# A change to a kernel

A Trainium2 kernel in Tile for eight cores. Each change is traced through the code before it is run; then its result is given, and at the end why.

## The inputs

From the reference program:

~~~python
D_MODEL = 1024
BATCH = 1
SEQ = 512
DEPTH = 2
N_MIXERS = 2
N_SSM_LAYERS = (DEPTH + 1) // 2
N_ATTN_LAYERS = DEPTH // 2
N_SUB = 3
D_FF = 2816
SSM_EXPAND = 2
D_INNER = SSM_EXPAND * D_MODEL
SSM_HEADDIM = 64
SSM_HEADS = D_INNER // SSM_HEADDIM
SSM_GROUPS = 4
SSM_STATE = 128
CONV_WIDTH = 3
CHUNK = 128
CONV_CH = D_INNER + 2 * SSM_GROUPS * SSM_STATE
SSM_IN = D_INNER + CONV_CH + 2 * SSM_HEADS
DA_HEADS = 8
DA_HEAD_DIM = 64
DA_V_DIM = 2 * DA_HEAD_DIM
DA_QK = DA_HEADS * 2 * DA_HEAD_DIM
DA_QKV = 2 * DA_QK + DA_HEADS * DA_V_DIM
Q_BLOCK = 128
ALPHA = (2 * DEPTH) ** 0.25
BETA = (8 * DEPTH) ** -0.25
LN_EPS = 1e-5
kernel_name = "hybrid_ssd_diffattn_macaron_deepnorm_adaln"
_drawn_inputs = setup_float32
def setup_float32(seed: int = 0) -> dict:
    key = jax.random.key(0)
    ks = jax.random.split(key, 24)
    f32 = jnp.float32
    nrm = lambda k, s, sc: jax.random.normal(k, s, f32) * sc
    NS, NA, H = N_SSM_LAYERS, N_ATTN_LAYERS, SSM_HEADS
    dt0 = jnp.exp(jax.random.uniform(ks[12], (NS, 2, H), f32) * (math.log(0.1) - math.log(0.001)) + math.log(0.001))
    return {
        "x": nrm(ks[0], (BATCH, SEQ, D_MODEL), 1.0),
        "c": nrm(ks[1], (BATCH, D_MODEL), 1.0),
        "ada_w": nrm(ks[2], (DEPTH, D_MODEL, N_SUB * 3 * D_MODEL), 0.1 * D_MODEL ** -0.5),
        "ada_b": nrm(ks[3], (DEPTH, N_SUB * 3 * D_MODEL), 0.01),
        "ln_g": 1.0 + nrm(ks[4], (DEPTH, N_SUB, D_MODEL), 0.01),
        "ln_b": nrm(ks[5], (DEPTH, N_SUB, D_MODEL), 0.01),
        "ffn_w_gate": nrm(ks[6], (DEPTH, 2, D_MODEL, D_FF), D_MODEL ** -0.5),
        "ffn_w_up": nrm(ks[7], (DEPTH, 2, D_MODEL, D_FF), D_MODEL ** -0.5),
        "ffn_w_down": nrm(ks[8], (DEPTH, 2, D_FF, D_MODEL), BETA * D_FF ** -0.5),
        "ssm_w_in": nrm(ks[9], (NS, D_MODEL, SSM_IN), D_MODEL ** -0.5),
        "ssm_conv_w": nrm(ks[10], (NS, CONV_WIDTH, CONV_CH), CONV_WIDTH ** -0.5),
        "ssm_conv_b": nrm(ks[11], (NS, CONV_CH), 0.01),
        "ssm_dt_bias": dt0 + jnp.log(-jnp.expm1(-dt0)),
        "ssm_a_log": jnp.log(jax.random.uniform(ks[13], (NS, 2, H), f32, 1.0, 16.0)),
        "ssm_d": 1.0 + nrm(ks[14], (NS, H), 0.01),
        "ssm_norm_g": 1.0 + nrm(ks[15], (NS, D_INNER), 0.01),
        "ssm_w_out": nrm(ks[16], (NS, D_INNER, D_MODEL), BETA * D_INNER ** -0.5),
        "attn_w_qkv": nrm(ks[17], (NA, D_MODEL, DA_QKV), D_MODEL ** -0.5),
        "attn_lambda": nrm(ks[18], (NA, 4, DA_HEAD_DIM), 0.1),
        "attn_subln_g": 1.0 + nrm(ks[19], (NA, DA_V_DIM), 0.01),
        "attn_w_out": nrm(ks[20], (NA, DA_HEADS * DA_V_DIM, D_MODEL), BETA * (DA_HEADS * DA_V_DIM) ** -0.5),
    }
def setup_float32(seed=0):
    import zlib
    import numpy as np
    out = dict(_drawn_inputs(seed))
    spreads = {}
    factors = {'ada_b': 4.031, 'ssm_conv_b': 8.0, 'ssm_d': 8.0, 'ssm_norm_g': 8.0, 'attn_subln_g': 8.0}
    for name, (base, spread) in spreads.items():
        noise = np.random.default_rng([zlib.crc32(name.encode()), seed]).standard_normal(out[name].shape)
        drawn = base * np.exp(spread * noise) if base else spread * noise
        out[name] = __import__('jax').numpy.asarray(drawn.astype(out[name].dtype))
    for name, factor in factors.items():
        out[name] = (out[name] * factor).astype(out[name].dtype)
    return out
def setup_inputs():
    return {k: jnp.asarray(v).astype(jnp.bfloat16) for k, v in setup_float32(0).items()}
~~~

## The kernel

This version passes the check below. Parts that the changes do not touch are left out, as marked.

~~~python
import math
import numpy as np
import ml_dtypes
from concourse import mybir
import concourse.bass as bass
BF = mybir.dt.bfloat16
F32 = mybir.dt.float32
ACT = mybir.ActivationFunctionType
ALU = mybir.AluOpType
AX = mybir.AxisListType
A8 = ("core_a", "core_b", "hbm")
GROUPS = [list(range(8))]
NSUB = 6
ALPHA = 4.0 ** 0.25
EPS = 1e-5
LAM_INIT = 0.8 - 0.6 * math.exp(-0.3)
def input_shard_spec():
    return {
        "c": (None, A8),
        "ada_w": (None, A8, None),
        "ffn_w_gate": (None, None, None, A8),
        "ffn_w_up": (None, None, None, A8),
# ... lines 23 to 30 left out
def kernel(tc, ins, outs):
    nc = tc.nc
    from contextlib import ExitStack
    with ExitStack() as es:
        ET = mybir.EngineType
        es.enter_context(tc.manual_schedule(engines={ET.PE, ET.Activation, ET.DVE, ET.Pool, ET.SP}))
        Kernel(tc, nc, ins, outs, es).build()
def weave(order, **gens):
    for name in order:
        next(gens[name], None)
    for g in gens.values():
        for _ in g:
            pass
class Kernel:
    def __init__(self, tc, nc, ins, outs, es):
        self.tc, self.nc, self.ins, self.outs = tc, nc, ins, outs
        self.const = es.enter_context(tc.sbuf_pool(name="const", bufs=1))
        self.wp = es.enter_context(tc.sbuf_pool(name="wp", bufs=1))
        self.ex = es.enter_context(tc.sbuf_pool(name="ex", bufs=1))
        self.wk = es.enter_context(tc.sbuf_pool(name="wk", bufs=1))
        self.sm = es.enter_context(tc.sbuf_pool(name="sm", bufs=4))
        self.ps = es.enter_context(tc.psum_pool(name="ps", bufs=1))
    def psum(self, tag, shape, dt=F32):
        return self.ps.tile(shape, dt, name="ps_" + tag, tag=tag, bufs={"mm": 3, "y": 3}.get(tag, 1))
    def ld(self, out, in_):
        ins = self.nc.sync.dma_start(out=out, in_=in_)
        if self.gate_ins is not None:
            info = mybir.DependencyInfo(mybir.DependencyClass.Sync, mybir.DependencyReason.DATA)
            self.tc.add_manual_dep(ins.ins, self.gate_ins.ins.name, info, reason="paced load")
        return ins
    def mark(self, ins):
        self.gate_ins = ins
    def next_loads(self, n):
        for _ in range(min(n, len(self.pend))):
            self.pend.pop(0)()
    def loads_first(self):
# ... lines 67 to 69 left out
        self.cT = const.tile([128, 1], BF, name="cT")
        ld(self.cT[:], ins["c"][:, :].rearrange("a p -> p a"))
        nc.scalar.preload_act_table_set("silu_and_others")
        self.aw = [wp.tile([128, 9216], BF, name="aw%d" % l, tag="aw") for l in range(2)]
        ld(self.aw[0][:, 0:2048], ins["ada_w"][0, :, 0:2048])
        self.xin = self.early.tile([128, 4, 1024], BF, name="xin")
# ... lines 76 to 83 left out
        self.cst = const.tile([128, 384], BF, name="cst")
        nc.scalar.dma_start(out=self.cst[:], in_=ctab[:, :])
        self.rows = [const.tile([128, 128], BF, name="rows%d" % r) for r in range(3)]
# ... lines 87 to 89 left out
        for l in range(2):
            for f in range(2):
                self.W[l, f] = (
                    wp.tile([128, 8, 352], BF, name="wg%d%d" % (l, f), tag="wg%d" % f),
                    wp.tile([128, 8, 352], BF, name="wu%d%d" % (l, f), tag="wu%d" % f),
                    wp.tile([128, 3, 1024], BF, name="wd%d%d" % (l, f), tag="wd%d" % f),
                )
    def load_ffn(self, l, f, part, ks=slice(0, 8)):
        ins, ld = self.ins, self.ld
        wg, wu, wd = self.W[l, f]
        if part < 2:
            w, n = ((wg, "ffn_w_gate"), (wu, "ffn_w_up"))[part]
            ld(w[:, ks], ins[n][l, f].rearrange("(k p) f -> p k f", p=128)[:, ks])
        else:
            ld(wd[:, 0:2, :], ins["ffn_w_down"][l, f, 0:256, :].rearrange("(k p) f -> p k f", p=128))
            ld(wd[0:96, 2, :], ins["ffn_w_down"][l, f, 256:352, :])
    def load_early(self):
        self.load_ffn(0, 0, 0, slice(0, 4))
    def load_aw(self, l, c0, c1):
        self.ld(self.aw[l][:, c0:c1], self.ins["ada_w"][l, :, c0:c1])
    def load_small(self, part):
        nc, ins, const, ld, pid = self.nc, self.ins, self.const, self.ld, self.pid
        R = self.rows[2]
# ... lines 113 to 127 left out
        else:
            self.dtb = const.tile([128, 8], BF, name="dtb")
            ld(self.dtb[:], ins["ssm_dt_bias"][0].flatten().partition_broadcast(128))
            self.alog = const.tile([128, 8], BF, name="alog")
            ld(self.alog[:], ins["ssm_a_log"][0].flatten().partition_broadcast(128))
            self.dsk = const.tile([128, 4], BF, name="dsk")
            ld(self.dsk[:], ins["ssm_d"][0].partition_broadcast(128))
            ld(self.rows[1][0:72, :], ins["ada_b"][1].rearrange("(b p) -> b p", p=128))
    def load_attn_small(self):
        nc, ins, const, ld, pid = self.nc, self.ins, self.const, self.ld, self.pid
        stab = nc.inline_tensor(np.array([[-(2.0 ** -(h + 1)) * 8.0] for h in range(8)], np.float32), name="stab")
        self.lamt = const.tile([128, 4, 64], BF, name="lamt")
        ld(self.lamt[:], ins["attn_lambda"][0].flatten().partition_broadcast(128).rearrange("p (a d) -> p a d", a=4))
        self.slope = const.tile([128, 1], F32, name="slope")
        ld(self.slope[:], stab[bass.ds(pid, 1), 0].partition_broadcast(128))
    def load_ssm(self):
# ... lines 144 to 147 left out
        self.wx = wp.tile([128, 8, 256], BF, name="wx")
        self.wz = wp.tile([128, 8, 256], BF, name="wz")
        self.wB = wp.tile([128, 8, 128], BF, name="wB")
        self.wC = wp.tile([128, 8, 128], BF, name="wC")
        self.wdt = wp.tile([128, 8, 64], BF, name="wdt")
        self.wso = wp.tile([128, 2, 1024], BF, name="wso")
# ... lines 154 to 160 left out
    def load_wso(self):
        self.ld(self.wso[:], self.ins["ssm_w_out"][0].rearrange("(k p) f -> p k f", p=128))
    def load_attn(self, part):
        wq, pid = self.ins["attn_w_qkv"], self.pid
        if part == 0:
            self.wqkv = [self.wp.tile([128, 8, 128], BF, name="wqkv%d" % j) for j in range(3)]
        if part < 3:
            self.ld(self.wqkv[part][:], wq[0, :, bass.ds(pid * 128 + 1024 * part, 128)].rearrange("(k p) f -> p k f", p=128))
        else:
            self.wao = self.wp.tile([128, 1024], BF, name="wao")
            self.ld(self.wao[:], self.ins["attn_w_out"][0])
    def consts(self):
        nc, const = self.nc, self.const
        self.ident = self.cst[:, 0:128]
        self.triF = self.cst[:, 128:256]
        self.triB = self.cst[:, 256:384]
        self.ones = const.tile([128, 128], BF, name="ones")
        nc.vector.memset(self.ones[:], 1.0)
        self.keep = const.tile([128, 512], BF, name="keep")
        nc.vector.memset(self.keep[:], 1.0)
        self.avg = const.tile([128, 128], BF, name="avg")
        nc.vector.memset(self.avg[:], 1.0 / 1024)
        self.chl = const.tile([128, 2], BF, name="chl")
        cf = const.tile([128, 1], F32, name="cf")
# ... lines 185 to 188 left out
        self.mods = [const.tile([128, 72], F32, name="mods%d" % l) for l in range(2)]
    def warm(self, n, tag="t"):
        p = self.psum(tag, [128, 512])
        for _ in range(n):
            self.nc.tensor.matmul(p[:], self.ones[:], self.keep[:], start=True, stop=True)
    def row_vec(self, r):
        nc = self.nc
        n = (72, 72, 115)[r]
        p = self.psum("t", [128, 128], BF)
        nc.tensor.transpose(p[:, 0:n], self.rows[r][0:n, :], self.cst[0:n, 0:n])
        v = self.const.tile([128, n], F32, name="vec%d" % r)
        nc.vector.tensor_copy(v[:], p[:, 0:n])
        self.vec[r] = v
    def ada(self, l, b0, b1, step=100, tag="t"):
# ... lines 203 to 209 left out
        part = self.const.tile([128, n], F32, name="part%d_%d" % (l, b0))
        self.last_part = nc.vector.tensor_reduce(out=part[:], in_=p[:, 0:n, :], axis=AX.X, op=ALU.add)
        allp = self.const.tile([128, 8, n], F32, name="allp%d_%d" % (l, b0))
        self.allgather(allp, part, "M")
        yield
        red = self.const.tile([128, n], F32, name="red%d_%d" % (l, b0))
        nc.vector.tensor_reduce(out=red[:], in_=allp[:].rearrange("p r b -> p b r"), axis=AX.X, op=ALU.add)
        nc.vector.tensor_tensor(out=self.mods[l][:, b0:b1], in0=red[:], in1=self.vec[l][:, b0:b1], op=ALU.add)
    def modvec(self, j, i):
        l, s = divmod(j, 3)
        return self.mods[l][:, (s * 3 + i) * 8 : (s * 3 + i + 1) * 8]
    def gate_vec(self, j):
        g = self.const.tile([128, 8], F32, name="gate%d" % j)
        f = 1.0 if j % 3 == 1 else 0.5
        self.nc.vector.tensor_scalar(out=g[:], in0=self.modvec(j, 2), scalar1=1.0, scalar2=f, op0=ALU.add, op1=ALU.mult)
        return g
    def ln_vecs(self, j):
# ... lines 227 to 231 left out
        s = const.tile([128, 8], F32, name="s%d" % j)
        t = const.tile([128, 8], F32, name="t%d" % j)
        m1 = const.tile([128, 8], F32, name="m1%d" % j)
        gA = const.tile([128, 8], F32, name="gA%d" % j)
        bA = const.tile([128, 8], F32, name="bA%d" % j)
# ... lines 237 to 244 left out
    def allgather(self, dst, src, stream):
        tc = self.tc
        with tc.collective(replica_groups=GROUPS, shared_outs=[dst[:]], sems=1, stream=stream) as cc:
            inc = cc.remote_dma_broadcast_einops(dst[:], src[:], remote_sem=cc.sems[0], repeat="R p f -> S p R f")
            cc.wait_inc(cc.sems[0], inc, acquire=[dst[:]])
    def alltoall(self, dst, src, stream):
        tc = self.tc
        with tc.collective(replica_groups=GROUPS, shared_outs=[dst[:]], sems=1, stream=stream) as cc:
            inc = cc.remote_dma_broadcast_einops(dst[:], src[:], remote_sem=cc.sems[0], rearrange="R p S f -> S p R f")
            cc.wait_inc(cc.sems[0], inc, acquire=[dst[:]])
    def first_input(self):
# ... lines 256 to 265 left out
        xown = self.early.tile([64, 1024], BF, name="xown")
# ... lines 267 to 271 left out
        u0 = self.early.tile([128, 8, 512], BF, name="u0")
        def flip(h, tag):
            banks = []
            for q in range(2):
                p = self.psum(tag, [128, 4, 256], BF)
                for k in range(4):
                    for cc in range(2):
                        nc.tensor.transpose(p[:, k, cc * 128 : (cc + 1) * 128], self.xin[:, 2 * h + cc, (4 * q + k) * 128 : (4 * q + k + 1) * 128], self.ident)
                banks.append(p)
            return banks
        def modulated(h, banks):
            for k in range(4):
                for q in range(2):
                    kk = 4 * q + k
                    o, i = u0[:, kk, h * 256 : (h + 1) * 256], banks[q][:, k, :]
                    if q and k:
                        nc.scalar.activation(o, i, ACT.Identity, bias=self.modvec(0, 0)[:, kk : kk + 1], scale=s[:, kk : kk + 1])
                    else:
                        nc.vector.tensor_scalar(out=o, in0=i, scalar1=s[:, kk : kk + 1], scalar2=self.modvec(0, 0)[:, kk : kk + 1], op0=ALU.mult, op1=ALU.add)
# ... lines 291 to 295 left out
        s = self.const.tile([128, 8], F32, name="s_in")
        nc.vector.tensor_scalar(out=s[:], in0=self.modvec(0, 1), scalar1=1.0, scalar2=None, op0=ALU.add)
        modulated(0, banks)
        def rest():
            modulated(1, flip(1, "y"))
            yield
            p = self.psum("t", [128, 8, 64], BF)
            for k in range(8):
                nc.tensor.transpose(p[:, k, :], xown[:, k * 128 : (k + 1) * 128], self.cst[0:64, 0:64])
            for h in range(2):
                xa = self.wk.tile([128, 8, 32], F32, name="xa%d" % h)
                nc.vector.tensor_scalar(out=xa[:], in0=p[:, :, 32 * h : 32 * h + 32], scalar1=ALPHA, scalar2=None, op0=ALU.mult)
                self.res[h] = xa
            yield
        self.res = [None, None]
        return [lambda k, h=h: u0[:, k, h * 256 : (h + 1) * 256] for h in range(2)], rest()
    def rsqrt(self, v, n):
        nc = self.nc
        I32 = mybir.dt.int32
        y = self.sm.tile([128, n], F32, name="rs_y%d" % n)
        t = self.sm.tile([128, n], F32, name="rs_t%d" % n)
# ... lines 317 to 326 left out
    def all_of(self, root):
        for y in root:
            pass
        return y
    def send(self, h, src):
        rec = self.ex.tile([128, 8, 256], BF, name="rec%d" % h)
        self.alltoall(rec, src, "AB"[h])
        self.rec[h] = rec
    def norm_half(self, j, h, vecs, peer=None):
# ... lines 336 to 341 left out
        zf = self.wk.tile([128, 8, 32], F32, name="zf%d" % h)
        nc.vector.tensor_tensor(out=flat(zf), in0=z[:], in1=flat(self.res[h]), op=ALU.add)
        zz = self.wk.tile([128, 2, 256], BF, name="zz%d" % h)
# ... lines 345 to 354 left out
        mean = self.sm.tile([128, 32], F32, name="mean")
        nc.vector.tensor_scalar(out=mean[:], in0=st[:, 0, :], scalar1=0.375, scalar2=None, op0=ALU.mult)
        m2 = self.sm.tile([128, 32], F32, name="m2")
        nc.vector.scalar_tensor_tensor(out=m2[:], in0=mean[:], scalar=64.0 / 9, in1=mean[:], op0=ALU.mult, op1=ALU.mult)
        var = self.sm.tile([128, 32], F32, name="var")
# ... lines 360 to 362 left out
        xc = self.wk.tile([128, 8, 32], F32, name="xc%d" % h)
        nc.vector.scalar_tensor_tensor(out=xc[:], in0=zf[:], scalar=0.375, in1=bt(mean[:]), op0=ALU.mult, op1=ALU.subtract)
        next(root)
        um = self.wk.tile([128, 8, 32], F32, name="um%d" % h)
# ... lines 367 to 384 left out
        if not last:
            u = self.ex.tile([128, 256], BF, name="u%d" % h)
            nc.vector.tensor_tensor(out=u[:].rearrange("p (a b) -> p a b", a=8), in0=um[:], in1=bf(t[:]), op=ALU.add)
            xa = self.wk.tile([128, 8, 32], F32, name="xa%d" % h)
            uT = self.ex.tile([128, 8, 256], BF, name="uT%d" % h)
# ... lines 390 to 399 left out
    def finish(self, h, um, y, bias):
        nc, tc = self.nc, self.tc
        xb = self.wk.tile([128, 8, 32], BF, name="xb%d" % h)
        xo = self.wk.tile([32, 1024], BF, name="xout%d" % h)
# ... lines 404 to 417 left out
        xg = self.wp.tile([32, 2, 8, 512], BF, name="xg%d" % h, tag="aw")
# ... lines 419 to 425 left out
    def project_out(self, h, mats, gate, dve=(1, 3), loads=0, send=True):
        nc = self.nc
        src = self.ex.tile([128, 8, 256], BF, name="src%d" % h)
        M = len(mats)
        tags = ["y", "y", "mm" if M == 2 else "y", "mm"]
        banks = [self.psum(tags[fp], [128, 2, 256]) for fp in range(4 if M == 3 else 2)]
        def mms(p, fp, ns):
            for e in range(2):
                for n in ns:
                    lt, r = mats[n]
                    nc.tensor.matmul(p[:, e, :], lt(fp * 2 + e), r, start=e == 0 and n == 0, stop=n == M - 1, skip_group_check=True)
        if M == 3:
            for fp in range(4):
                mms(banks[fp], fp, (0, 1))
        g = gate()
        for fp in range(4):
            if fp == len(banks):
                banks.append(self.psum(tags[fp], [128, 2, 256]))
            p = banks[fp]
            mms(p, fp, (2,) if M == 3 else range(M))
            if fp in dve:
                o = src[:, :, fp * 64 : fp * 64 + 64].rearrange("p s (e t) -> p e s t", e=2)
                i = nc.vector.tensor_tensor(out=o, in0=p[:].rearrange("p e (s t) -> p e s t", t=32),
                                            in1=g[:, 2 * fp : 2 * fp + 2].unsqueeze(2).unsqueeze(3).to_broadcast([128, 2, 8, 32]), op=ALU.mult)
                if fp == 3 and loads:
                    self.mark(i)
            else:
                for e in range(2):
                    fb = fp * 2 + e
                    nc.scalar.activation(src[:, :, fb * 32 : (fb + 1) * 32], p[:, e, :].rearrange("p (s t) -> p s t", t=32), ACT.Copy, scale=g[:, fb : fb + 1])
            if fp == 3:
                self.src = src
                if send:
                    self.send(h, src)
                self.next_loads(loads)
            yield
    def ffn_half(self, j, h, gate):
# ... lines 463 to 465 left out
        hT = self.wk.tile([128, 3, 256], BF, name="hT%d" % h)
        u = self.u[h]
        N = (128, 128, 96)
        p = {}
        def mms(hb, e, ks=range(8)):
            n = N[hb]
            if e == 0 and ks[0] == 0:
                p[hb] = self.psum("mm", [128, 2, 256])
            w = (wg, wu)[e]
            for k in ks:
                nc.tensor.matmul(p[hb][:n, e, :], w[:, k, hb * 128 : hb * 128 + n], u(k), start=k == 0, stop=k == 7)
        def act(hb):
            n = N[hb]
            sg = self.wk.tile([128, 256], F32, name="sg", bufs=3)
            nc.scalar.activation(sg[:n], p[hb][:n, 0, :], ACT.Silu)
            nc.vector.tensor_tensor(out=hT[:n, hb, :], in0=sg[:n], in1=p[hb][:n, 1, :], op=ALU.mult)
# ... lines 482 to 504 left out
        yield from self.project_out(h, mats, gate, loads={(0, 1): 2, (2, 0): 3, (2, 1): 2, (3, 0): 2}.get((j, h), 0))
    def ssm_setup(self, part):
        nc, const = self.nc, self.const
        V = self.vec[2]
        pl = nc.gpsimd
        if part == 0:
            self.cdiag = const.tile([128, 4, 3, 128], BF, name="cdiag")
# ... lines 512 to 515 left out
        if part == 0:
            self.nw = const.tile([128, 2], F32, name="nw")
            pl.tensor_scalar(out=self.nw[:], in0=V[:, 96:98], scalar1=0.375, scalar2=None, op0=ALU.mult)
            self.dcol = const.tile([128, 2], F32, name="dcol")
# ... lines 520 to 522 left out
            self.id8 = const.tile([8, 8], F32, name="id8")
            pl.tensor_copy(self.id8[:], self.cst[0:8, 0:8])
            self.dtbf = const.tile([128, 8], F32, name="dtbf")
            pl.tensor_copy(self.dtbf[:], self.dtb[:])
            self.wdo = const.tile([128, 8, 2, 4], BF, name="wdo")
            pl.tensor_copy(self.wdo[:], self.wdt[:].rearrange("p k (d h) -> p k d h", d=2)[:, :, :, bass.ds(self.pid * 4, 4)])
        else:
            self.ddiag = const.tile([128, 2, 128], BF, name="ddiag")
            for b in range(2):
                nc.scalar.activation(self.ddiag[:, b, :], self.ident, ACT.Copy, scale=self.dcol[:, b : b + 1])
    def ssm_alloc(self):
        nc, mx = self.nc, self.mx
        self.S = S = {}
        S["raw"] = mx.tile([128, 4, 514], BF, name="raw")
        S["zs"] = mx.tile([128, 2, 512], BF, name="zs")
        S["xc"] = mx.tile([128, 4, 512], BF, name="xc")
        S["yz"] = mx.tile([128, 2, 512], F32, name="yz")
        S["sq"] = mx.tile([128, 2, 512], BF, name="sq")
        S["yn"] = mx.tile([128, 2, 512], BF, name="yn")
        S["Bt"] = mx.tile([128, 4, 128], BF, name="Bt")
        for n in ("dt", "ncs", "wdec", "dtot"):
            S[n] = [mx.tile([128, 2, 8], F32, name="%s%d" % (n, h)) for h in range(2)]
        for n in ("ah", "al"):
            S[n] = [mx.tile([128, 2, 8], BF, name="%s%d" % (n, h)) for h in range(2)]
# ... lines 547 to 549 left out
        self.Aneg = self.const.tile([128, 8], F32, name="Aneg")
# ... lines 551 to 554 left out
    def ssm_proj(self, h, w, b, out):
        for k in range(8):
            self.nc.tensor.matmul(out, w[:, k, b * 128 : (b + 1) * 128], self.u[h](k), start=k == 0, stop=k == 7)
    def ssm_dt(self, h):
        nc = self.nc
        u = self.u[h]
        pd = self.psum("mm", [8, 256])
        for k in range(8):
            nc.tensor.matmul(pd[:], self.wdo[:, k, :, :].rearrange("p d h -> p (d h)"), u(k), start=k == 0, stop=k == 7)
        dsb = self.mwk.tile([8, 256], F32, name="dsb")
        self.S["dsb", h] = dsb
        return nc.vector.tensor_copy(dsb[:], pd[:])
    def ssm_softplus(self, h, between=lambda: None):
        nc, S = self.nc, self.S
        dsb = S["dsb", h]
        pt = self.psum("t", [128, 2, 8])
        for cc in range(2):
            nc.tensor.transpose(pt[:, cc, :], dsb[:, cc * 128 : (cc + 1) * 128], self.id8[:])
        f32t = lambda n: self.mwk.tile([128, 2, 8], F32, name=n)
# ... lines 574 to 585 left out
    def ssm_cumsum(self, h):
        nc, S = self.nc, self.S
# ... lines 588 to 590 left out
        for d in range(2):
            o = cs[:, 0, :, 4 * d : 4 * d + 4]
            nc.tensor.matmul(o, tri[d], ah[:, :, 4 * d : 4 * d + 4], start=True, stop=False)
            nc.tensor.matmul(o, tri[d], al[:, :, 4 * d : 4 * d + 4], start=False, stop=True)
        nc.tensor.matmul(cs[:, 1], self.ones[:], ah[:], start=True, stop=False)
        nc.tensor.matmul(cs[:, 1], self.ones[:], al[:], start=False, stop=True)
        ncs, wdec, dtot = S["ncs"][h], S["wdec"][h], S["dtot"][h]
        nc.vector.tensor_scalar(out=ncs[:], in0=cs[:, 0], scalar1=-1.0, scalar2=None, op0=ALU.mult)
        nc.vector.tensor_tensor(out=wdec[:], in0=cs[:, 1], in1=ncs[:], op=ALU.add)
        nc.scalar.activation(wdec[:], wdec[:], ACT.Exp)
        nc.scalar.activation(dtot[:], cs[:, 1], ACT.Exp)
# ... lines 602 to 604 left out
    def ssm_masks(self, h, c2s=(0, 1)):
        nc, S = self.nc, self.S
        tri = (self.triF, self.triB)
        for c2 in c2s:
            m = [self.mwk.tile([128, 4, 128], BF, name="M%d" % d) if d else self.mx.tile([128, 4, 128], BF, name="M%d_%d" % (h, c2)) for d in range(2)]
            for d in range(2):
                i = nc.gpsimd.tensor_tensor(out=m[d][:], in0=tri[d].unsqueeze(1).to_broadcast([128, 4, 128]),
                                        in1=S["dt"][h][:, c2, 4 * d : 4 * d + 4].unsqueeze(2).to_broadcast([128, 4, 128]), op=ALU.mult)
            nc.gpsimd.tensor_tensor(out=m[0][:], in0=m[0][:], in1=m[1][:], op=ALU.add)
            S["M"][2 * h + c2] = m[0]
            if (h, c2) == (0, 0):
                self.mark(i)
                self.next_loads(7)
    def ssm_xbc(self, h, i, p):
        self.nc.scalar.copy(self.S["raw"][:, i : i + 2, 1 + h * 256 : 257 + h * 256], p[:])
    def ssm_conv(self, h, blocks=(2, 3, 0, 1)):
        nc, S = self.nc, self.S
        V = self.vec[2]
        lo, hi = ((0, 255), (255, 512))[h]
        for i in blocks:
            p = self.psum("mm", [128, 257])
            for jj in range(3):
                nc.tensor.matmul(p[:, 0 : hi - lo], self.cdiag[:, i, jj, :], S["raw"][:, i, lo + jj : hi + jj], start=jj == 0, stop=jj == 2)
            nc.scalar.activation(S["xc"][:, i, lo:hi], p[:, 0 : hi - lo], ACT.Silu, bias=V[:, 110 + i : 111 + i])
    def ssm_z_mm(self, h):
        pz = self.psum("mm", [128, 2, 256])
        for b in range(2):
            self.ssm_proj(h, self.wz, b, pz[:, b, :])
        return pz
    def ssm_z_act(self, h, pz):
        self.nc.scalar.activation(self.S["zs"][:, :, h * 256 : (h + 1) * 256], pz[:], ACT.Silu)
    def ssm_z(self, h):
        self.ssm_z_act(h, self.ssm_z_mm(h))
    def ssm_decay(self, cc, tag="mm"):
        nc, S = self.nc, self.S
        h, c2 = divmod(cc, 2)
        tri = (self.triF, self.triB)
        bc = []
        for d in range(2):
            p = self.psum(tag, [128, 4, 128])
            for hh in range(4):
                for n, v in enumerate((S["ah"][h], S["al"][h])):
                    nc.tensor.matmul(p[:, hh, :], v[:, c2, 4 * d + hh : 4 * d + hh + 1].to_broadcast([128, 128]), tri[d], start=n == 0, stop=n == 1)
            bc.append(p)
        S["bc", cc] = bc
    def ssm_t0(self, cc):
        S = self.S
        h, c2 = divmod(cc, 2)
        S[cc, "t1"] = t1 = self.mwk.tile([128, 4, 128], F32, name="t1")
        for hh in range(4):
            self.nc.scalar.activation(t1[:, hh, :], S["bc", cc][0][:, hh, :], ACT.Identity, bias=S["ncs"][h][:, c2, hh : hh + 1])
    def ssm_t1(self, cc):
        nc, S = self.nc, self.S
        h, c2 = divmod(cc, 2)
        bc, ncs = S["bc", cc], S["ncs"][h]
        if (cc, "t1") not in S:
            self.ssm_t0(cc)
        t1 = S[cc, "t1"]
        for hh in range(4):
            nc.vector.scalar_tensor_tensor(out=t1[:, hh, :], in0=bc[1][:, hh, :], scalar=ncs[:, c2, 4 + hh : 5 + hh], in1=t1[:, hh, :], op0=ALU.add, op1=ALU.min)
        S["t1", cc] = t1
    def ssm_exp(self, cc, parts=("ec", "E"), ds=(0, 1)):
        nc, S = self.nc, self.S
        if "ec" in parts:
            for d in ds:
                if (d, cc) in ((0, 0), (1, 3)):
                    continue
                ec = self.mx.tile([128, 4, 128], BF, name="ec%d_%d" % (d, cc))
                nc.scalar.activation(ec[:], S["bc", cc][d][:], ACT.Exp)
                S["ec"][d, cc] = ec
        if "E" in parts:
            E = self.mx.tile([128, 4, 128], BF, name="E%d" % cc)
            nc.scalar.activation(E[:], S["t1", cc][:], ACT.Exp)
            S["E"][cc] = E
    def ssm_em(self, cc):
        self.S["W"][cc] = self.S["E"][cc]
        self.nc.vector.tensor_tensor(out=self.S["E"][cc][:], in0=self.S["E"][cc][:], in1=self.S["M"][cc][:], op=ALU.mult)
    def ssm_tokens(self, cc):
        nc, S = self.nc, self.S
        sl = slice(cc * 128, (cc + 1) * 128)
        p = self.psum("mm", [128, 384], BF)
        for i in (2, 0, 1):
            nc.tensor.transpose(p[:, i * 128 : (i + 1) * 128], S["xc"][:, i, sl], self.ident)
        S["xt"][cc] = xt = self.mx.tile([128, 3, 128], BF, name="xt%d" % cc)
        if cc == 2:
            nc.vector.tensor_copy(xt[:].rearrange("p a b -> p (a b)"), p[:])
        else:
            nc.scalar.copy(xt[:].rearrange("p a b -> p (a b)"), p[:])
    def ssm_wdecs(self):
        nc, S = self.nc, self.S
        f = lambda t, cc: S[t][cc // 2][:, cc % 2, 0:4]
        b = lambda t, cc: S[t][cc // 2][:, cc % 2, 4:8]
        wv = S["wv"]
        wv.update({(0, 1, 2): f("wdec", 1), (0, 2, 3): f("wdec", 2),
                        (1, 3, 2): b("wdec", 3), (1, 2, 1): b("wdec", 2), (1, 1, 0): b("wdec", 1)})
        for d, cc, to in ((1, 3, 1), (1, 2, 0), (1, 3, 0), (0, 0, 2), (0, 1, 3), (0, 0, 3)):
            v = self.mx.tile([128, 4], F32, name="wv%d%d%d" % (d, cc, to))
            step = 1 if d == 0 else -1
            nc.gpsimd.tensor_tensor(out=v[:], in0=wv[d, cc, to - step], in1=(f if d == 0 else b)("dtot", to - step), op=ALU.mult)
            wv[d, cc, to] = v[:]
    def ssm_xw(self, d, cc, to, eng):
        S = self.S
        S["xw"][d, cc, to] = xw = self.mwk.tile([128, 4, 64], BF, name="xw%d%d%d" % (d, cc, to), bufs=1)
        eng.tensor_tensor(out=xw[:], in0=S["xt"][cc][:, 0:2, :].rearrange("p a (e d) -> p (a e) d", e=2),
                          in1=S["wv"][d, cc, to].unsqueeze(2).to_broadcast([128, 4, 64]), op=ALU.mult)
    def ssm_states(self, *targets):
        nc, S = self.nc, self.S
        n = len(targets)
        p = self.psum("z", [128, n, 256])
        for i, (d, to) in enumerate(targets):
            ccs = range(to) if d == 0 else range(3, to, -1)
            for cc in ccs:
                nc.tensor.matmul(p[:, i, :], S["xt"][cc][:, 2, :], S["xw"][d, cc, to][:].rearrange("p h d -> p (h d)"), start=cc == ccs[0], stop=cc == ccs[-1])
        hb = self.mx.tile([128, n, 256], BF, name="Hb%d%d" % targets[0])
        nc.scalar.copy(hb[:], p[:])
        for i, t in enumerate(targets):
            S["H"][t] = hb[:, i]
    def ssm_cb(self, cc):
        nc, S = self.nc, self.S
        sl = slice(cc * 128, (cc + 1) * 128)
        pcb = self.psum("t", [128, 128])
        nc.tensor.matmul(pcb[:], S["xc"][:, 2, sl], S["xc"][:, 3, sl], start=True, stop=True)
        S["cb", cc] = cb = self.mwk.tile([128, 128], BF, name="cb")
        nc.scalar.copy(cb[:], pcb[:])
    def ssm_mcb(self, cc):
        S = self.S
        self.nc.gpsimd.tensor_tensor(out=S["M"][cc][:], in0=S["M"][cc][:], in1=S["cb", cc][:].unsqueeze(1).to_broadcast([128, 4, 128]), op=ALU.mult)
    def ssm_w(self, cc):
        S = self.S
        S["W"][cc] = S["E"][cc]
        self.nc.vector.tensor_tensor(out=S["W"][cc][:], in0=S["E"][cc][:], in1=S["cb", cc][:].unsqueeze(1).to_broadcast([128, 4, 128]), op=ALU.mult)
    def ssm_ec(self, d, cc, eng):
        S = self.S
        ec = S["ec"][d, cc]
        eng.tensor_tensor(out=ec[:], in0=ec[:], in1=S["xc"][:, 3, cc * 128 : (cc + 1) * 128].unsqueeze(1).to_broadcast([128, 4, 128]), op=ALU.mult)
    def ssm_y(self, cc):
        nc, S = self.nc, self.S
        sl = slice(cc * 128, (cc + 1) * 128)
        y = self.psum("y", [128, 2, 128])
        for b in range(2):
            nc.tensor.matmul(y[:, b, :], self.ddiag[:, b, :], S["xc"][:, b, sl], start=b == 0, stop=False, skip_group_check=True)
        xt = S["xt"][cc][:, 0:2, :].rearrange("p a (e d) -> p (a e) d", e=2)
        for hh in range(4):
            o = y[64 * (hh % 2) : 64 * (hh % 2) + 64, hh // 2, :]
            ops = [(xt[:, hh, :], S["W"][cc][:, hh, :])]
            ops += [(S["H"][d, cc][:, 64 * hh : 64 * hh + 64], S["ec"][d, cc][:, hh, :]) for d in range(2) if (d, cc) in S["H"]]
            for n, (lt, r) in enumerate(ops):
                nc.tensor.matmul(o, lt, r, start=False, stop=n == len(ops) - 1, skip_group_check=True)
        nc.vector.tensor_tensor(out=S["yz"][:, :, sl], in0=y[:], in1=S["zs"][:, :, sl], op=ALU.mult)
        nc.scalar.activation(S["sq"][:, :, sl], S["yz"][:, :, sl], ACT.Square)
    def ssm_ssq(self, h):
        nc, S = self.nc, self.S
        pq = self.psum("mm", [128, 2])
        for c2 in range(2):
            cc = 2 * h + c2
            for b in range(2):
                nc.tensor.matmul(pq[:, c2 : c2 + 1], S["sq"][:, b, cc * 128 : (cc + 1) * 128], self.ones[:, 0:1], start=b == 0, stop=b == 1)
        ssq = self.mx.tile([128, 2], F32, name="ssq%d" % h)
        self.last = nc.vector.tensor_copy(ssq[:], pq[:])
        allq = self.mx.tile([128, 8, 2], F32, name="allq%d" % h)
        self.allgather(allq, ssq, "M")
        S["allq", h] = allq
    def ssm_rms_start(self, h):
        nc, S = self.nc, self.S
        allq = S["allq", h]
        q = self.mx.tile([128, 2], F32, name="q%d" % h)
        g0 = (self.pid // 2) * 2
        nc.vector.tensor_reduce(out=q[:], in_=allq[:, bass.ds(g0, 2), :].rearrange("p r c -> p c r"), axis=AX.X, op=ALU.add)
        nc.vector.tensor_scalar(out=q[:], in0=q[:], scalar1=1.0 / 512, scalar2=EPS, op0=ALU.mult, op1=ALU.add)
        return q
    def ssm_rms_rows(self, h, rq):
        nc, S = self.nc, self.S
        rh = self.mx.tile([128, 2], BF, name="rh%d" % h)
        rl = self.mx.tile([128, 2], BF, name="rl%d" % h)
        nc.vector.tensor_copy(rh[:], rq[:])
        nc.vector.tensor_tensor(out=rl[:], in0=rq[:], in1=rh[:], op=ALU.subtract)
        S["rb", h] = rb = self.psum("mm", [128, 2, 128])
        for c2 in range(2):
            for n, v in enumerate((rh, rl)):
                nc.tensor.matmul(rb[:, c2, :], v[:, c2 : c2 + 1].to_broadcast([128, 128]), self.ident, start=n == 0, stop=n == 1)
    def ssm_yn(self, h):
        nc, S = self.nc, self.S
        V = self.vec[2]
        hs = slice(h * 256, (h + 1) * 256)
        for b in range(2):
            nc.vector.scalar_tensor_tensor(out=S["yn"][:, b, hs], in0=S["yz"][:, b, hs], scalar=self.nw[:, b : b + 1],
                                           in1=S["rb", h][:].rearrange("p a b -> p (a b)"), op0=ALU.mult, op1=ALU.mult)
    def ssm_out(self, h, gate, dve):
        hs = slice(h * 256, (h + 1) * 256)
        mats = [(lambda fb, b=b: self.wso[:, b, fb * 128 : (fb + 1) * 128], self.S["yn"][:, b, hs]) for b in range(2)]
        return self.project_out(h, mats, gate, dve)
    def ssm(self):
        nc, S = self.nc, self.S
        V, G = nc.vector, nc.gpsimd
        EXP, SILU = "natural_log_exp_and_others", "silu_and_others"
        self.ssm_dt(0)
        yield
        p = self.psum("mm", [128, 2, 256])
        self.ssm_proj(0, self.wB, 0, p[:, 0, :])
        self.ssm_softplus(0)
# ... lines 805 to 807 left out
        yield
        p = self.psum("mm", [128, 2, 256])
        self.ssm_proj(0, self.wx, 0, p[:, 0, :])
        self.ssm_cumsum(0)
# ... lines 812 to 835 left out
        self.ssm_softplus(1, lambda: self.ssm_t1(1))
        p = self.psum("mm", [128, 2, 256])
        self.ssm_proj(1, self.wB, 0, p[:, 0, :])
        self.ssm_proj(1, self.wC, 0, p[:, 1, :])
# ... lines 840 to 842 left out
        self.ssm_xbc(1, 2, p)
        p = self.psum("mm", [128, 2, 256])
        self.ssm_proj(1, self.wx, 0, p[:, 0, :])
        self.ssm_proj(1, self.wx, 1, p[:, 1, :])
# ... lines 847 to 859 left out
        for cc in (3, 2, 1):
# ... lines 861 to 878 left out
        for d, cc, to in ((1, 3, 2), (0, 0, 2), (0, 1, 3), (0, 2, 3)):
# ... lines 880 to 917 left out
    def attn_setup(self):
        nc, const, wk = self.nc, self.const, self.wk
        lp = const.tile([128, 2, 64], F32, name="lp")
        lv = self.lamt[:].rearrange("p (a b) d -> p a b d", b=2)
        nc.vector.tensor_tensor(out=lp[:], in0=lv[:, :, 0, :], in1=lv[:, :, 1, :], op=ALU.mult)
        ls = const.tile([128, 2], F32, name="ls")
        nc.vector.tensor_reduce(out=ls[:], in_=lp[:], axis=AX.X, op=ALU.add)
        nc.scalar.activation(ls[:], ls[:], ACT.Exp)
        yield
        self.nlam = const.tile([128, 1], F32, name="nlam")
        nc.vector.tensor_scalar(out=self.nlam[:], in0=ls[:, 0:1], scalar1=LAM_INIT, scalar2=-1.0, op0=ALU.add, op1=ALU.mult)
        nc.vector.tensor_tensor(out=self.nlam[:], in0=self.nlam[:], in1=ls[:, 1:2], op=ALU.add)
        self.dist = const.tile([128, 896], F32, name="dist")
        nc.gpsimd.iota(self.dist[:], pattern=[[-1, 896]], base=384, channel_multiplier=1, allow_small_or_imprecise_dtypes=True)
        nc.scalar.activation(self.dist[:], self.dist[:], ACT.Abs)
        nc.scalar.activation(self.dist[:], self.dist[:], ACT.Copy, scale=self.slope[:, 0:1])
        self.subg = const.tile([128, 1], F32, name="subg")
        nc.vector.tensor_scalar(out=self.subg[:], in0=self.vec[2][:, 114:115], scalar1=1.0 - LAM_INIT, scalar2=None, op0=ALU.mult)
    def attn_proj(self, h):
        nc, S = self.nc, self.S
        u = self.u[h]
        hs = slice(h * 256, (h + 1) * 256)
        p = self.psum("mm", [128, 2, 256])
        for e in range(2):
            for k in range(8):
                nc.tensor.matmul(p[:, e, :], self.wqkv[e][:, k, :], u(k), start=k == 0, stop=k == 7)
            if e:
                nc.scalar.copy(S["qk"][:, :, hs], p[:])
            yield
        pv = self.psum("mm", [128, 256])
        for k in range(8):
            nc.tensor.matmul(pv[:], self.wqkv[2][:, k, :], u(k), start=k == 0, stop=k == 7)
        vs = self.mwk.tile([128, 256], BF, name="vs")
        nc.scalar.copy(vs[:], pv[:])
        yield
        p = self.psum("t", [128, 2, 128], BF)
        for cc in range(2):
            nc.tensor.transpose(p[:, cc, :], vs[:, cc * 128 : (cc + 1) * 128], self.ident)
        if h:
            nc.scalar.copy(S["vt"][:, 2 * h : 2 * h + 2, :], p[:])
        else:
            nc.vector.tensor_copy(S["vt"][:, 2 * h : 2 * h + 2, :], p[:])
        yield
    def attn_mm(self, i, m):
        qk = self.S["qk"]
        self.S["sc", i, m] = sc = self.psum("mm", [128, 512])
        self.nc.tensor.matmul(sc[:], qk[64 * m : 64 * m + 64, 0, i * 128 : (i + 1) * 128], qk[64 * m : 64 * m + 64, 1, :], start=True, stop=True)
    def attn_soft(self, i, m):
        nc, S, wk = self.nc, self.S, self.mwk
        if m == 0:
            S["sums", i] = self.sm.tile([128, 2], F32, name="sums")
            if i % 2 == 0:
                S["rs", i // 2] = self.mx.tile([128, 2, 2], F32, name="rs%d" % (i // 2))
        s = wk.tile([128, 512], F32, name="s%d" % m)
        mx = self.sm.tile([128, 1], F32, name="mx%d" % m)
        ins = nc.vector.tensor_tensor_reduce(out=s[:], in0=S["sc", i, m][:], in1=self.dist[:, 384 - 128 * i : 896 - 128 * i], scale=-0.125, scalar=3.0e38,
                                       op0=ALU.add, op1=ALU.min, accum_out=mx[:])
        if (i, m) == (0, 0):
            self.mark(ins)
            self.next_loads(3)
        S["pm", i, m] = pm = wk.tile([128, 512], BF, name="pm%d" % m)
        nc.scalar.activation(pm[:], s[:], ACT.Exp, bias=mx[:], scale=-1.0, accum_out=S["sums", i][:, m : m + 1])
    def attn_w(self, i):
        nc, S, wk = self.nc, self.S, self.mwk
        h, c2 = divmod(i, 2)
        rs = S["rs", h][:, c2, :]
        nc.vector.reciprocal(rs, S["sums", i][:])
        c = self.sm.tile([128, 1], F32, name="c")
        nc.vector.scalar_tensor_tensor(out=c[:], in0=rs[:, 1:2], scalar=self.nlam[:, 0:1], in1=S["sums", i][:, 0:1], op0=ALU.mult, op1=ALU.mult)
        yield
        S["w", i] = w = wk.tile([128, 512], BF, name="aw_")
        nc.vector.scalar_tensor_tensor(out=w[:], in0=S["pm", i, 1][:], scalar=c[:, 0:1], in1=S["pm", i, 0][:], op0=ALU.mult, op1=ALU.add)
        yield
    def attn_T(self, i):
        nc, S, wk = self.nc, self.S, self.mwk
        w = S["w", i]
        pt = self.psum("t", [128, 4, 128], BF)
        for jj in range(4):
            nc.tensor.transpose(pt[:, jj, :], w[:, jj * 128 : (jj + 1) * 128], self.ident)
        S["wT", i] = wT = wk.tile([128, 4, 128], BF, name="wT")
        nc.scalar.copy(wT[:], pt[:])
    def attn_o(self, i):
        nc, S = self.nc, self.S
        h, c2 = divmod(i, 2)
        if c2 == 0:
            S["o", h] = self.psum("y" if h else "z", [128, 2, 128])
            S["q", h] = self.mx.tile([128, 2], F32, name="q%d" % h)
        o = S["o", h]
        for jj in range(4):
            nc.tensor.matmul(o[:, c2, :], S["wT", i][:, jj, :], S["vt"][:, jj, :], start=jj == 0, stop=jj == 3)
        ob = self.mwk.tile([128, 128], F32, name="ob")
        nc.scalar.activation(ob[:], o[:, c2, :], ACT.Square, scale=S["rs", h][:, c2, 0:1], accum_out=S["q", h][:, c2 : c2 + 1])
    def attn_norm(self, h):
        nc, S = self.nc, self.S
        q, o = S["q", h], S["o", h]
        nc.vector.tensor_scalar(out=q[:], in0=q[:], scalar1=1.0 / 128, scalar2=EPS, op0=ALU.mult, op1=ALU.add)
        yield
        for r in self.rsqrt(q[:], 2):
            yield
        nc.vector.scalar_tensor_tensor(out=r[:], in0=r[:], scalar=0.375, in1=S["rs", h][:, :, 0], op0=ALU.mult, op1=ALU.mult)
        yield
        on = self.mwk.tile([128, 2, 128], BF, name="on")
        nc.vector.tensor_tensor(out=on[:], in0=o[:], in1=r[:].unsqueeze(2).to_broadcast([128, 2, 128]), op=ALU.mult)
        yield
        po = self.psum("zt"[h], [128, 2, 128], BF)
        for c2 in range(2):
            nc.tensor.transpose(po[:, c2, :], on[:, c2, :], self.ident)
        nc.scalar.activation(S["oT"][:, h * 256 : (h + 1) * 256], po[:].rearrange("p a b -> p (a b)"), ACT.Copy, scale=self.subg[:, 0:1])
        yield
    def attn_out(self, h, gate):
        S = self.S
        for _ in self.project_out(h, [(lambda fb: self.wao[:, fb * 128 : (fb + 1) * 128], S["oT"][:, h * 256 : (h + 1) * 256])], gate, () if h else (1, 3), send=h == 0):
            pass
    def attn_rest(self, gate, proj, nA):
        order = """p p p m00 m01 p s00 s01 m10 m11 s10 s11 m20 m21 w0 w0 m30 t0 k w1 w1 o0 t1 k o1 s20 m31 s21 s30 n0 n0 s31 n0 n0 n0 n0 w2 n0
                   n0 n0 w2 w3 w3 u0 j t2 j o2 j t3 j o3 j n1 n1 n1 n1 n1 n1 n1 n1 A n1 A u1 K A A S A"""
        step = {}
        for op in order.split():
            a = [int(c) for c in op[1:]]
            if op[0] == "m":
                self.attn_mm(*a)
            elif op[0] == "s":
                self.attn_soft(*a)
            elif op[0] == "t":
                self.attn_T(*a)
            elif op[0] == "o":
                self.attn_o(*a)
            elif op[0] == "k":
                self.warm(1, "y")
            elif op[0] == "p":
                next(proj)
            elif op[0] == "j":
                self.warm(1, "mm")
            elif op[0] == "K":
                self.warm(6, "mm")
            elif op[0] == "S":
                self.send(1, self.src)
            elif op[0] in "wn":
                if op not in step:
                    step[op] = (self.attn_w if op[0] == "w" else self.attn_norm)(*a)
                next(step[op])
            elif op[0] == "u":
                self.attn_out(a[0], gate)
                if a[0]:
                    self.nc.scalar.preload_act_table_set("silu_and_others")
            else:
                next(nA, None)
    def build(self):
# ... lines 1066 to 1073 left out
        V = {}
        gates = {}
        def gate(j):
            def get():
                if j not in gates:
                    gates[j] = self.gate_vec(j)
                return gates[j]
            return get
        def vecs(j):
            def get():
                if j not in V:
                    V[j] = self.ln_vecs(j)
                return V[j]
            return get
        P = self.pend
# ... lines 1089 to 1094 left out
        def ada_mid():
            ada = self.ada(0, 16, 24)
            next(ada)
            self.mark(self.last_part)
            self.load_aw(0, 3072, 6144)
            self.load_small(2)
            self.load_ssm()
            self.load_attn_small()
            yield
            yield from ada
            yield
        def ada_ssm():
            self.row_vec(2)
            ada = self.ada(0, 24, 48)
            next(ada)
            self.mark(self.last_part)
            self.next_loads(4)
            yield
            self.ssm_setup(0)
            yield
            next(ada, None)
            self.ssm_setup(1)
            yield
# ... lines 1118 to 1120 left out
        lam = self.attn_setup()
        with tc.sbuf_pool(name="mx1", bufs=1) as self.mx, tc.sbuf_pool(name="mwk1", bufs=2) as self.mwk:
            self.ssm_alloc()
            next(lam)
# ... lines 1125 to 1163 left out
        with tc.sbuf_pool(name="mx4", bufs=1) as self.mx, tc.sbuf_pool(name="mwk4", bufs=2) as self.mwk:
            self.S = {"qk": self.mx.tile([128, 2, 512], BF, name="qk"), "vt": self.mx.tile([128, 4, 128], BF, name="vt"), "oT": self.mx.tile([128, 512], BF, name="oT")}
# ... lines 1166 to 1174 left out
        last = self.norm_half(5, 1, vecs(5))
        self.warm(10, "mm")
        next(last)
        self.warm(3, "mm")
        next(last)
        self.warm(10, "mm")
        for _ in last:
            pass
    def after_mixer(self, j, vecs):
        for h in range(2):
            yield from self.norm_half(j, h, vecs(j))
    def ffn_a(self, i, j, gate, vecs):
        weave("fffnffnffnn", f=self.ffn_half(j, 0, gate(j)), n=self.norm_half(i, 1, vecs(i)))
    def ffn_b(self, j, gate, vecs):
        weave("fffnffnffnn", f=self.ffn_half(j, 1, gate(j)), n=self.norm_half(j, 0, vecs(j)))
~~~

## The check

Each version is built for the chip and then run in the instruction-level simulator with its race detector on. The run must end, and the outputs must be finite and agree with the reference within bounds. A version can fail by a data race, a semaphore race, a deadlock, NaN or inf, wrong values, a read of memory that it has not written, or a refusal by the build. The simulator fills memory that was never written with NaN and refuses most reads of bytes that still belong to an earlier tile. Tile gives a tile its slot at its first write; tiles of one tag take their slots in the order in which the code first writes them, while other ready work may be reordered; a deadlock over slots is found when the kernel is built.

## Change 1, to the kernel above

~~~diff
--- before.py
+++ after.py
@@ -937,26 +937,26 @@
         nc, S = self.nc, self.S
         u = self.u[h]
         hs = slice(h * 256, (h + 1) * 256)
-        p = self.psum("mm", [128, 2, 256])
-        for e in range(2):
+        tag = "y" if h else "mm"
+        for e in (1, 0):
+            p = self.psum(tag, [128, 256])
             for k in range(8):
-                nc.tensor.matmul(p[:, e, :], self.wqkv[e][:, k, :], u(k), start=k == 0, stop=k == 7)
-            if e:
-                nc.scalar.copy(S["qk"][:, :, hs], p[:])
+                nc.tensor.matmul(p[:], self.wqkv[e][:, k, :], u(k), start=k == 0, stop=k == 7)
+                if h and e == 0 and k == 3:
+                    yield
+            if h and e == 0:
+                yield
+            nc.scalar.copy(S["qk"][:, e, hs], p[:])
             yield
-        pv = self.psum("mm", [128, 256])
-        for k in range(8):
-            nc.tensor.matmul(pv[:], self.wqkv[2][:, k, :], u(k), start=k == 0, stop=k == 7)
-        vs = self.mwk.tile([128, 256], BF, name="vs")
-        nc.scalar.copy(vs[:], pv[:])
-        yield
-        p = self.psum("t", [128, 2, 128], BF)
+        pv = self.psum(tag, [128, 2, 128])
         for cc in range(2):
-            nc.tensor.transpose(p[:, cc, :], vs[:, cc * 128 : (cc + 1) * 128], self.ident)
+            for k in range(8):
+                nc.tensor.matmul(pv[:, cc, :], u(k)[:, 4 * cc : 4 * cc + 4, :], self.wqkv[2][:, k, :], start=k == 0, stop=k == 7)
+            yield
         if h:
-            nc.scalar.copy(S["vt"][:, 2 * h : 2 * h + 2, :], p[:])
+            nc.scalar.copy(S["vt"][:, 2 * h : 2 * h + 2, :], pv[:])
         else:
-            nc.vector.tensor_copy(S["vt"][:, 2 * h : 2 * h + 2, :], p[:])
+            nc.vector.tensor_copy(S["vt"][:, 2 * h : 2 * h + 2, :], pv[:])
         yield
     def attn_mm(self, i, m):
         qk = self.S["qk"]
@@ -984,16 +984,14 @@
         nc.vector.reciprocal(rs, S["sums", i][:])
         c = self.sm.tile([128, 1], F32, name="c")
         nc.vector.scalar_tensor_tensor(out=c[:], in0=rs[:, 1:2], scalar=self.nlam[:, 0:1], in1=S["sums", i][:, 0:1], op0=ALU.mult, op1=ALU.mult)
-        yield
-        S["w", i] = w = wk.tile([128, 512], BF, name="aw_")
-        nc.vector.scalar_tensor_tensor(out=w[:], in0=S["pm", i, 1][:], scalar=c[:, 0:1], in1=S["pm", i, 0][:], op0=ALU.mult, op1=ALU.add)
-        yield
+        S["dc", i] = dc = wk.tile([128, 128], BF, name="dc")
+        nc.vector.tensor_scalar(out=dc[:], in0=self.ident, scalar1=c[:, 0:1], scalar2=None, op0=ALU.mult)
     def attn_T(self, i):
         nc, S, wk = self.nc, self.S, self.mwk
-        w = S["w", i]
-        pt = self.psum("t", [128, 4, 128], BF)
-        for jj in range(4):
-            nc.tensor.transpose(pt[:, jj, :], w[:, jj * 128 : (jj + 1) * 128], self.ident)
+        pt = self.psum("t", [128, 4, 128])
+        for m, r in enumerate((self.ident, S["dc", i][:])):
+            for jj in range(4):
+                nc.tensor.matmul(pt[:, jj, :], S["pm", i, m][:, jj * 128 : (jj + 1) * 128], r, start=m == 0 and jj == 0, stop=m == 1, skip_group_check=True)
         S["wT", i] = wT = wk.tile([128, 4, 128], BF, name="wT")
         nc.scalar.copy(wT[:], pt[:])
     def attn_o(self, i):
@@ -1029,8 +1027,8 @@
         for _ in self.project_out(h, [(lambda fb: self.wao[:, fb * 128 : (fb + 1) * 128], S["oT"][:, h * 256 : (h + 1) * 256])], gate, () if h else (1, 3), send=h == 0):
             pass
     def attn_rest(self, gate, proj, nA):
-        order = """p p p m00 m01 p s00 s01 m10 m11 s10 s11 m20 m21 w0 w0 m30 t0 k w1 w1 o0 t1 k o1 s20 m31 s21 s30 n0 n0 s31 n0 n0 n0 n0 w2 n0
-                   n0 n0 w2 w3 w3 u0 j t2 j o2 j t3 j o3 j n1 n1 n1 n1 n1 n1 n1 n1 A n1 A u1 K A A S A"""
+        order = """p p m00 m01 m10 s00 p s01 p s10 m11 p s11 p w0 m20 s20 m21 t0 s21 m30 w1 m31 s30 t1 o0 s31 k o1
+                   n0 w2 n0 n0 n0 n0 t2 n0 w3 n0 n0 n0 t3 u0 j o2 j o3 j n1 n1 n1 n1 n1 n1 n1 n1 A n1 A u1 K A A S A"""
         step = {}
         for op in order.split():
             a = [int(c) for c in op[1:]]
@@ -1052,9 +1050,11 @@
                 self.warm(6, "mm")
             elif op[0] == "S":
                 self.send(1, self.src)
-            elif op[0] in "wn":
+            elif op[0] == "w":
+                self.attn_w(*a)
+            elif op[0] == "n":
                 if op not in step:
-                    step[op] = (self.attn_w if op[0] == "w" else self.attn_norm)(*a)
+                    step[op] = self.attn_norm(*a)
                 next(step[op])
             elif op[0] == "u":
                 self.attn_out(a[0], gate)
~~~

### Trace

1. The hunks in order.
- `attn_proj`: iterates `for e in (1, 0)`, one `psum(tag, [128, 256])` bank per e, with tag "y" for h=1 and "mm" for h=0. It adds yields for h=1. It drops `vs` and its transposes, and forms V directly in `pv` [128, 2, 128] with `u(k)[:, 4 * cc : 4 * cc + 4, :]` stationary.
- `attn_w`: no longer a generator. It writes `dc` [128, 128] BF instead of `aw_`.
- `attn_T`: `pt` becomes F32 (2 KiB, one bank, tag "t"), and eight matmuls replace four transposes.
- `order`: a new sequence with `p` in different places.
- Dispatch: "w" calls `attn_w` directly, and "n" keeps the generator dictionary.

2. Does V come out in the same layout? Before, `vs` was [d, tokens] and its transpose gave [tokens, d]. Now `pv[:, cc, :]` = `u(k)` block transposed times `wqkv[2][:, k, :]`, which is [128 tokens, 128 d]. `u` has shape [128, 256] viewed as 8 feature blocks of 32 tokens, and `allgather` places each rank at `uT[:, R, :]`. So a three-dimensional `u(k)` of 8 ranks by 32 tokens fits the slice: 4 ranks × 32 = 128 columns. The line that builds the lambda is left out, so its exact form is not settled here. The second group's `start` clears the bank's bits after group cc=0 is finished, which loses nothing, because the Trainium skill (PSUM page) says that only bits are cleared, not data.

3. Is `attn_T` arithmetically right? The first matmul, m=0 jj=0, has `start=True` and clears the bank. Then jj=1..3 with m=0 find clear bits and overwrite. m=1 adds to all four blocks. The columns jj·128 to jj·128+127 are disjoint. The result is pm0ᵀ + pm1ᵀ·diag(c), which is the transpose of the old `w`. `dc` is written by `tensor_scalar` in `attn_w` before each t: w0 before t0, w1 before t1, w2 before t2, w3 before t3. The values hold.

4. Do the slots of `pm0` and `pm1` (bufs=2) form a cycle? s20 needs the slot of `pm` (0,0), now last read by t0, which the order writes after s20. On ACT the s20 Exp waits for t0. On PE, m21 and then t0 come next. m21 is the sixth score bank and needs the slot of m10, freed by the DVE op of s10. t0 needs `dc` 0 and the "t" bank, neither of which waits for the s20 Exp. So PE proceeds and ACT is released. The same holds for s30 and t1: t1 needs the t0 copy to `wT`, which sits on ACT before the s30 Exp, and m31 needs the slot of m20, freed by the DVE part of s20, which needs an `s0` slot read by the s00 Exp. No cycle appears.

5. Do the "y" banks suffice? h=1 takes three: e=1, e=0 and `pv`. The first `k` takes the fourth and waits for the e=1 copy, which is already issued. `S["o", 1]` and the project-out banks come later. The "n0" count is 9 before and 9 after, and n1 remains 9. That place closes.

6. Does the new `order` run `attn_proj(1)` to its end? Old generator, h=1: a yield after e=0, after e=1, after `vs`, and after the `vt` copy. That makes 4 yields. The old order had `p p p` and one later `p`, exactly 4 calls of `next(proj)`. The fourth performed the `vt` copy. A generator already advanced would have raised on the fourth call, since `next(proj)` has no default, so a plain `attn_proj(1)` starts fresh. The caller's line is left out, but it is unchanged.

7. New generator, h=1, counted by hand:
- next 1: e=1 matmuls and copy into `qk[:, 1, 256:512]`, yield.
- next 2: e=0, k=0..3, yield at `k == 3`.
- next 3: k=4..7, yield at `if h and e == 0`.
- next 4: copy into `qk[:, 0, 256:512]`, yield.
- next 5: `pv` cc=0, yield.
- next 6: `pv` cc=1, yield.
- next 7: `nc.scalar.copy(S["vt"][:, 2 * h : 2 * h + 2, :], pv[:])`, yield.
Seven calls are needed.

8. Calls in the new order: `p p m00 m01 m10 s00 p s01 p s10 m11 p s11 p w0`. That is 2, then one after s00 (3), after s01 (4), after m11 (5), after s11 (6). From `w0` to the final `A` no op begins with "p". So there are six calls. The needed `qk` copies are in time: keys at call 1 before m00, queries at call 4 before m20. The seventh step, the only printed writer of `vt[:, 2:4, :]`, is not reached in `attn_rest`.

9. Could another line write those bytes before the first read? `attn_proj(0)` writes `vt[:, 0:2, :]`. A drain of `proj` in the left-out lines after `attn_rest` would come after `o0`, whose loop `for jj in range(4)` reads `S["vt"][:, jj, :]` with jj=2 and 3. Extra yields in a wrapper would only lengthen the count. Tile gives the whole `vt` tile its slot at the h=0 write, so the reads at jj=2,3 have an address but no data of their own.

10. What lies in those bytes? `vt` belongs to pool "mx4", opened after "mx1" has closed. If that space was reused, the bytes (offset 2048+512 onward in the pool if `qk` comes first) belonged to SSM tiles, and the first tile of "mx1" printed is `raw`, 4112 bytes per partition. The simulator refuses a read of such bytes. If the space was never written it holds NaN. Either way the first faulty event is the read in `attn_o(0)`.

11. Weighing: the slot order, the PSUM flags and the layouts close on the printed lines. The missing seventh step is certain on every schedule. The forecast is that the matmul of `o0` at jj=2 reads the half of `vt` that nothing has written.

Verdict before the run: it reads memory that it has not written, or goes out of bounds (chance of passing: 4 in 100).

### Result

The version was refused by the build.

~~~text
AssertionError: matmul: the stationary operand (lhsT) lowers to [[2048, 128], [256, 4], [1, 32]], which must be a [K, M] pattern with exactly one free dimension (got 3 dims including the partition dim); slice or rearrange lhsT so its free dims merge (the compiler back end: "RHS AP can only have one free dimension")
~~~

## Trying a fix

The message refuses the stationary operand `u(k)[:, 4 * cc : 4 * cc + 4, :]` of the new `pv` matmul. In [[2048, 128], [256, 4], [1, 32]], 2048 is the row of `uT` [128, 8, 256], 256 the step between ranks, and 4 by 32 are the tokens. Since 256 is not 32, the two free dimensions do not merge. The old line streamed `u(k)` as the moving operand. A repair can lay each block's 256 tokens side by side: a copy into a contiguous tile keeps V formed directly, where `vs` and its transposes would undo that. Steps 7 and 8 hold too: a fresh h=1 generator needs seven calls and `order` gives six. At h=0 the yields grew from four to five, and the caller, not printed, likely was not adapted.

~~~diff
--- before.py
+++ after.py
@@ -939,4 +939,7 @@
         hs = slice(h * 256, (h + 1) * 256)
         tag = "y" if h else "mm"
+        ut = self.mx.tile([128, 8, 256], BF, name="ut%d" % h)
+        for k in range(8):
+            nc.vector.tensor_copy(ut[:, k, :].rearrange("p (a b) -> p a b", a=8), u(k))
         for e in (1, 0):
             p = self.psum(tag, [128, 256])
@@ -952,6 +955,7 @@
         for cc in range(2):
             for k in range(8):
-                nc.tensor.matmul(pv[:, cc, :], u(k)[:, 4 * cc : 4 * cc + 4, :], self.wqkv[2][:, k, :], start=k == 0, stop=k == 7)
-            yield
+                nc.tensor.matmul(pv[:, cc, :], ut[:, k, cc * 128 : (cc + 1) * 128], self.wqkv[2][:, k, :], start=k == 0, stop=k == 7)
+            if h or cc:
+                yield
         if h:
             nc.scalar.copy(S["vt"][:, 2 * h : 2 * h + 2, :], pv[:])
@@ -1028,5 +1032,5 @@
             pass
     def attn_rest(self, gate, proj, nA):
-        order = """p p m00 m01 m10 s00 p s01 p s10 m11 p s11 p w0 m20 s20 m21 t0 s21 m30 w1 m31 s30 t1 o0 s31 k o1
+        order = """p p m00 m01 m10 s00 p s01 p s10 m11 p s11 p p w0 m20 s20 m21 t0 s21 m30 w1 m31 s30 t1 o0 s31 k o1
                    n0 w2 n0 n0 n0 n0 t2 n0 w3 n0 n0 n0 t3 u0 j o2 j o3 j n1 n1 n1 n1 n1 n1 n1 n1 A n1 A u1 K A A S A"""
         step = {}
~~~

Each stationary slice of `ut` is now 128 adjacent columns, in the rank-by-token order that `vt` needs. The seventh `p` writes `vt[:, 2:4, :]` before `o0`, and h=0 is back at four yields. `ut0` and `ut1` add 8 KiB per partition to "mx4", which holds far less than "mx1" did. For their source, the Vector copies wait only for gathers sent earlier. The left-out caller of `attn_proj` and the slot order of `pm0` and `pm1` remain the main risks. Chance of passing: 80 in 100.

The patched version passed the check.

The run confirms that the build accepts the flat slices of `ut` and that the outputs agree; the patched version was not run on a chip. The patch cures the fault. V stays directly formed, at the price of eight Vector copies per half and 8 KiB per partition for the two halves together. Neither yield change was tested alone: "likely was not adapted" guesses at a left-out caller, and "wait only for gathers sent earlier" rests on left-out lines.

## Why change 1 failed

The deciding rule is the one that the message states, for a matmul without `perf_mode=DoubleRow`: a stationary operand is a `[K, M]` pattern with exactly one free dimension, so its free steps and counts have to merge. Before the change `u(k)` was only ever the moving operand in `attn_proj`, and the stationary `self.wqkv[2][:, k, :]` was a contiguous run of 128. Exchanging the two places exposed the gathered layout.

On a chip. The build refuses this version, so no program exists and nothing reaches a chip.

The trace in hindsight. Step 2 went wrong. It wrote that a three-dimensional `u(k)` "fits the slice: 4 ranks × 32 = 128 columns", counting elements and never strides, and did not ask whether a stationary operand may keep two free dimensions. The printed `uT` shape, the gather's `"R p f -> S p R f"` and the 8 blocks of 32 in `u` pointed to the gap between ranks, although the line that builds the lambda is left out. The slice's own three indices showed that `u(k)` is not flat.

Step 11 carried the error on: its claim that "the layouts close on the printed lines" does not follow, since step 2 had left the form of `u(k)` unsettled. The read in `attn_o(0)`, which step 10 took for the first faulty event, was not the first: the build refuses the `pv` matmul before anything runs.

Steps 7 to 10 found a second matter, seven calls needed against six `p`. No run showed it, since the build stopped first. The patched version keeps seven yields for h=1 and adds a seventh `p` before `w0`, so it does not have the shortfall. As both were mended together, its pass does not prove that matter alone.

To carry over. When a change gives a matmul without `perf_mode=DoubleRow` a new stationary operand, by a swap or otherwise, write out the step and count of each free dimension of the new stationary operand from its tile's shape, and check that they merge into one.
